# A change to a kernel

A Trainium2 kernel in raw Bass for eight cores. Each change is traced through the code before it is run; then its result is given, and at the end why.

## The inputs

From the reference program:

~~~python
D_MODEL = 1024
BATCH = 1
SEQ = 512
DEPTH = 1
CHUNK = 64
Q_BLOCK = 128
DSA_WIDTH = D_MODEL // 2
DSA_HEAD_DIM = 64
DSA_HEADS = DSA_WIDTH // DSA_HEAD_DIM
IDX_HEADS = 8
IDX_DIM = 64
TOPK_MAX = 256
HG_WIDTH = D_MODEL - DSA_WIDTH
HG_DK = 128
HG_HEADS = HG_WIDTH // HG_DK
HG_DV = HG_WIDTH // HG_HEADS
D_FF = ((8 * D_MODEL // 3 + 255) // 256) * 256
ALPHA = (2.0 * DEPTH) ** 0.25
BETA = (8.0 * DEPTH) ** -0.25
LN_EPS = 1e-5
RMS_EPS = 1e-6
SPLIT_SIZES = (DSA_WIDTH, DSA_WIDTH, DSA_WIDTH, IDX_HEADS * IDX_DIM, IDX_DIM, IDX_HEADS,
               HG_HEADS * HG_DK, HG_HEADS * HG_DK, HG_WIDTH, HG_WIDTH)
D_PROJ = sum(SPLIT_SIZES)
kernel_name = "hybrid_dsa_hgrn2_deepnorm_block"
_drawn_inputs = setup_inputs
def setup_inputs(seed: int = 0) -> dict:
    key = jax.random.key(seed)
    keys = jax.random.split(key, 16)
    f32 = jnp.float32
    x = jax.random.normal(keys[0], (BATCH, SEQ, D_MODEL), f32)
    col_scale = []
    for j, s in enumerate(SPLIT_SIZES):
        col_scale.append(jnp.full((s,), BETA if j in (2, 8) else 1.0, f32))
    col_scale = jnp.concatenate(col_scale)
    w_in = jax.random.normal(keys[1], (DEPTH, D_MODEL, D_PROJ), f32) * (D_MODEL ** -0.5) * col_scale
    w_out = jax.random.normal(keys[2], (DEPTH, D_MODEL, D_MODEL), f32) * (D_MODEL ** -0.5) * BETA
    hg_lb_logits = 0.1 * jax.random.normal(keys[3], (DEPTH + 1, HG_HEADS * HG_DK), f32)
    hg_norm_g = 1.0 + 0.02 * jax.random.normal(keys[4], (DEPTH, HG_WIDTH), f32)
    ln1_g = 1.0 + 0.02 * jax.random.normal(keys[5], (DEPTH, D_MODEL), f32)
    ln1_b = 0.02 * jax.random.normal(keys[6], (DEPTH, D_MODEL), f32)
    w_gate = jax.random.normal(keys[7], (DEPTH, D_MODEL, D_FF), f32) * (D_MODEL ** -0.5) * BETA
    w_up = jax.random.normal(keys[8], (DEPTH, D_MODEL, D_FF), f32) * (D_MODEL ** -0.5) * BETA
    w_down = jax.random.normal(keys[9], (DEPTH, D_FF, D_MODEL), f32) * (D_FF ** -0.5) * BETA
    ln2_g = 1.0 + 0.02 * jax.random.normal(keys[10], (DEPTH, D_MODEL), f32)
    ln2_b = 0.02 * jax.random.normal(keys[11], (DEPTH, D_MODEL), f32)
    return {"x": x, "w_in": w_in, "w_out": w_out, "hg_lb_logits": hg_lb_logits,
            "hg_norm_g": hg_norm_g, "ln1_g": ln1_g, "ln1_b": ln1_b, "w_gate": w_gate,
            "w_up": w_up, "w_down": w_down, "ln2_g": ln2_g, "ln2_b": ln2_b}
def setup_inputs(seed=0):
    import zlib
    import numpy as np
    out = dict(_drawn_inputs(seed))
    spreads = {}
    factors = {'hg_lb_logits': 3.249,
     'hg_norm_g': 8.0,
     'ln1_g': 2.694,
     'ln1_b': 2.732,
     'ln2_g': 2.921,
     'ln2_b': 2.83}
    for name, (base, spread) in spreads.items():
        noise = np.random.default_rng([zlib.crc32(name.encode()), seed]).standard_normal(out[name].shape)
        drawn = base * np.exp(spread * noise) if base else spread * noise
        out[name] = __import__('jax').numpy.asarray(drawn.astype(out[name].dtype))
    for name, factor in factors.items():
        out[name] = (out[name] * factor).astype(out[name].dtype)
    return out
~~~

## The kernel

This version passes the check below. Parts that the changes do not touch are left out, as marked.

~~~python
from contextlib import ExitStack
import concourse.bass as bass
from concourse import mybir
F32 = mybir.dt.float32
F32R = mybir.dt.float32r
I32 = mybir.dt.int32
ALU = mybir.AluOpType
ACT = mybir.ActivationFunctionType
CORES = 8
P = 128
SEQ, D = 512, 1024
OWN = SEQ // CORES
PRIOR = SEQ - OWN
TILES = SEQ // P
KT = D // P
HEADS, DH = 8, 64
PAIRS = HEADS // 2
TOPK = 128
HG = 4
CH = 64
PRIOR_CHUNKS = PRIOR // CH
FF = 2816
FT = FF // P
ALPHA = 2.0 ** 0.25
LN_EPS, RMS_EPS = 1e-5, 1e-6
IDX_SCALE = (64 ** -0.5) * (8 ** -0.5)
NEG = -3.0e38
TAKEN = -3.4e38
FAR = -1.0e30
LEVELS = [32, 16, 8, 4, 2, 1]
NL = len(LEVELS)
assert OWN == CH == DH
CHUNKS = [(c, min(512, FF - c)) for c in range(0, FF, 512)]
IQ, HQ, DQ, HGATE = range(4)
OWN_COLUMNS = ((1536, 2120), (0, 3656))
OUT_TILES = [4, 5, 6, 7, 0, 1, 2, 3]
FFN_TILES = [0, 1, 4, 5, 2, 3, 6, 7]
def ffn_tiles(c):
    return 2 * 512 // CHUNKS[c][1]
SLABS = ([("in", "ik", 2048, 72)]
# ... lines 41 to 49 left out
NS = len(SLABS)
NDOWN = FT // 2
SPLIT = [n for n, s in enumerate(SLABS) if s[0] in ("in", "x")]
OWN_SLABS = [n for n, s in enumerate(SLABS) if s[0] == "own"]
VALUE0 = SLABS.index(("value", 3144, 0))
OUT0 = SLABS.index(("out", 0))
DOWN0 = SLABS.index(("down", 0))
FFN_SLABS = [[n for n, s in enumerate(SLABS) if s[:2] == ("ffn", c)] for c in range(len(CHUNKS))]
RING = 11
DECAYED, LOGITS, TURNED = "decayed", "logits", "turned"
USED = list(range(NS))
FREED = [(s, None) for s in range(RING)]
# ... lines 62 to 71 left out
PLACES = RING + 8
def slot_of(n):
    return FREED[n][0]
def loaded(n):
    return 16 * sum(1 for m in range(n + 1) if slot_of(m) == slot_of(n))
UNITS = [(k, u, SLABS[n][1]) for k, n in enumerate(SPLIT) for u in range(2 if SLABS[n][3] == 256 else 1)]
OF_KIND = {kind: [j for j, v in enumerate(UNITS) if v[2] == kind] for _, _, kind in UNITS}
NU = len(UNITS)
IK_BANK, IW_BANK = 4, 5
MIX_BANK, DOWN_BANK = 5, 6
FIRST = [(0, 1), (1, 2), (2, 4), (4, 6), (6, 8)]
PIECE_OF = [i for i, (a, b) in enumerate(FIRST) for _ in range(a, b)]
X1T_BANK = (7, 4, 2, 3)
AT_BANK = [2 * (h // 4) + h % 2 for h in range(HEADS)]
AT_HALF = [(0, 1, 1, 0)[h % 4] for h in range(HEADS)]
def slab_arrays(w_in, w_out, w_gate, w_up, w_down):
    import numpy as np
    rows = {"in": w_in[0].reshape(KT, P, -1), "out": w_out[0].reshape(KT, P, -1), "gate": w_gate[0].reshape(KT, P, -1),
            "up": w_up[0].reshape(KT, P, -1), "down": w_down[0].reshape(FT, P, -1)}
    made = {"in": [], "ik": [], "out": [], "ffn": [], "down": []}
    def beside(a, b):
        return np.stack([a, b], axis=1).transpose(2, 0, 1, 3).reshape(P, -1)
    for s in SLABS:
# ... lines 95 to 114 left out
def array_of(n):
    def name(m):
        kind = SLABS[m][0]
        return "ik" if SLABS[m][1] == "ik" else "in" if kind in ("own", "value") else kind
    return name(n), sum(1 for m in range(n) if name(m) == name(n))
def build(nc, first, x_own, absent, columns, ln1_g, ln1_b, ln2_g, ln2_b, slabs, out):
    with ExitStack() as ctx:
        def sem(name):
            return ctx.enter_context(nc.semaphore(name))
        top = [16512]
        def at(name, shape, dt, offset):
            return nc.alloc_sbuf_tensor_at(name, shape, dt, offset=offset)
        def keep(name, shape, dt=F32):
            size = 4
            for s in shape[1:]:
                size *= s
            t = at(name, shape, dt, top[0])
            top[0] += (size + 31) // 32 * 32
            assert top[0] <= 229344, (name, top[0])
            return t
        ctx.enter_context(nc.sbuf_tensor("arena", [P, 52000], F32))
        ident = keep("ident", [P, P])
        level_mask = keep("level_mask", [P, NL, CH // 2], I32)
        dist = keep("dist", [P, SEQ])
        gone = keep("gone", [P, SEQ])
        neg_slope = keep("neg_slope", [P, PAIRS])
# ... lines 141 to 150 left out
        rsum = keep("rsum", [P, PAIRS])
        rinv = keep("rinv", [P, PAIRS])
        chunk_sum = keep("chunk_sum", [P, HG, PRIOR_CHUNKS])
        stats = keep("stats", [P, 2, 2, 6])
        moments = keep("moments", [P, 2, 2])
        rstd = keep("rstd", [P, 2])
        eps_ln = keep("eps_ln", [P, 1])
# ... lines 158 to 174 left out
        GT = keep("GT", [P, HG, SEQ])
# ... lines 176 to 194 left out
        AT = keep("AT", [P, TILES, HG, OWN])
# ... lines 196 to 198 left out
        hgT = keep("hgT", [P, HG, OWN])
        aT = keep("aT", [P, PAIRS, OWN])
# ... lines 201 to 208 left out
        E = at("E", [P, NL, HG, OWN], F32, yT_at)
# ... lines 210 to 215 left out
        x1 = at("x1", [P, 512], F32, hq_at + 2048)
        o_n = at("o_n", [P, 2, P], F32, score_at)
        o_sq = at("o_sq", [P, 2, P], F32, score_at + 1024)
        x1n = at("x1n", [P, 512], F32, hq_at)
        x1T = at("x1T", [P, KT, OWN], F32, xo_at)
        g1, b1, g2, b2 = (at(t, [P, 512], F32, w_hi_at + 8192 + 2048 * i) for i, t in enumerate(("g1", "b1", "g2", "b2")))
        silu_n = at("silu_n", [P, 2, 512], F32, v_at)
        h_n = at("h_n", [P, 2, 512], F32, v_at + 4096)
        hT = at("hT", [P, FT, OWN], F32, kk_at)
        more = [at(f"more{i}", [P, 2048], F32, offset) for i, offset in enumerate(
            [G_at, kT_at, yT_at, bm_at] + [xT_at + 8192 * i for i in range(4)])]
        ps = ctx.enter_context(nc.psum_tensor("ps", [P, 8, 512], F32))
# ... lines 228 to 230 left out
        small_loaded, gone_loaded, res_loaded, par_loaded = (
            sem(s) for s in ("small_loaded", "gone_loaded", "res_loaded", "par_loaded"))
        hf_done, hf_out, iw_done = sem("hf_done"), sem("hf_out"), sem("iw_done")
        hi_done, lo_done, slab_used = sem("hi_done"), sem("lo_done"), sem("slab_used")
        const_step, ident_ready, consts_ready = sem("const_step"), sem("ident_ready"), sem("consts_ready")
        xT_hi_done, xT_lo_done, xo_ready = (sem(s) for s in ("xT_hi_done", "xT_lo_done", "xo_ready"))
        unit_done, unit_out = sem("unit_done"), sem("unit_out")
        own_copied, own_ps, own_out = sem("own_copied"), sem("own_ps"), sem("own_out")
# ... lines 239 to 254 left out
        hg_scaled, r_step = sem("hg_scaled"), sem("r_step")
        qk_done, masked, exp_done, rinv_done, normed = (
            sem(s) for s in ("qk_done", "masked", "exp_done", "rinv_done", "normed"))
        pT_done, pT_out, pv_done, aT_out = sem("pT_done"), sem("pT_out"), sem("pv_done"), sem("aT_out")
        res_step, ln_step, ln_norm = sem("res_step"), sem("ln_step"), sem("ln_norm")
        stats_done, stats_spread = sem("stats_done"), sem("stats_spread")
        x1T_ps, x1T_act, x1T_dve, x1_step = sem("x1T_ps"), sem("x1T_act"), sem("x1T_dve"), sem("x1_step")
        silu_done, h_done, h_ps, hT_out = (sem(s) for s in ("silu_done", "h_done", "h_ps", "hT_out"))
        last_step, stored = sem("last_step"), sem("stored")
        block = ctx.enter_context(nc.Block())
        def raw(n):
            s = slot_of(n)
            return ring[:, s, :] if s < RING else more[s - RING][:]
        def wait_slab(eng, n):
            eng.wait_ge(slab_loaded[slot_of(n)], loaded(n))
        def wait_used(eng, n):
            if n == SPLIT[0]:
                eng.wait_ge(iw_done, 1)
            elif n in SPLIT:
                eng.wait_ge(unit_done, sum(1 for k, _, _ in UNITS if SPLIT[k] <= n))
            else:
                eng.wait_ge(slab_used, sum(1 for m in range(n + 1) if m not in SPLIT))
        def ik_raw(n):
            return raw(n)[:, 0:KT * 72].rearrange("p (k c) -> p k c", c=72)[:, :, 0:DH]
        def ik_parts(w):
            v = w.rearrange("p (k c) -> p k c", c=P)
            return v[:, :, 0:DH], v[:, :, DH:P]
        def unit_bank(j):
            return IK_BANK if UNITS[j][2] == "ik" else j % 2
        def blocks(t, m):
            v = t.rearrange("p h (b t) -> p (h b) t", t=2 * m)
            return v[:, :, 0:m], v[:, :, m:2 * m]
        @block.sync
        def _(sp):
            def load(n):
                before = FREED[n][1]
                if before == DECAYED:
                    sp.wait_ge(kd_mul, 1)
                elif before == LOGITS:
                    sp.wait_ge(qk_done, 2)
                elif before == TURNED:
                    sp.wait_ge(pT_done, PAIRS)
                elif before is not None:
                    wait_used(sp, before)
                name, row = array_of(n)
                size = slabs[name].shape[2]
                sp.dma_start(raw(n)[:, 0:size], slabs[name][row]).then_inc(slab_loaded[slot_of(n)], 16)
            for i, (a, b) in enumerate(FIRST):
                sp.dma_start(first_raw[:, a:b, :], first[:, a:b, :]).then_inc(first_loaded[i], 16)
            sp.dma_start(small_t[:], columns).then_inc(small_loaded, 16)
            own_rows, parameters = ([n for n, f in enumerate(FREED[:NS]) if f[1] == e] for e in (LOGITS, VALUE0 + 1))
            for n in range(OWN_SLABS[KT // 2]):
                load(n)
            sp.dma_start(gone[0:OWN, :], absent.partition_broadcast(OWN).rearrange("p a s -> p (a s)")
                         ).then_inc(gone_loaded, 16)
            for n in range(OWN_SLABS[KT // 2], own_rows[0]):
                load(n)
            for n in range(own_rows[0], parameters[0]):
                load(n)
            sp.wait_ge(unit_done, OF_KIND["y"][3] + 1)
            sp.dma_start(x1[:], x_own).then_inc(res_loaded, 16)
            for t, v in ((g1, ln1_g), (b1, ln1_b), (g2, ln2_g), (b2, ln2_b)):
                for half in range(2):
                    sp.dma_start(t[OWN * half:OWN * (half + 1), :],
                                 v[:, 512 * half:512 * (half + 1)].partition_broadcast(OWN).rearrange("p a d -> p (a d)")
                                 ).then_inc(par_loaded, 16)
            for n in range(parameters[0], NS):
                load(n)
            sp.wait_ge(last_step, 2)
            sp.dma_start(out[:, 0:256], x1[:, 0:256]).then_inc(stored, 16)
            sp.wait_ge(stored, 32)
        @block.tensor
        def _(pe):
            mm, turn = nc.tensor.matmul, nc.tensor.transpose
            def three(o, a_hi, a_lo, b_hi, b_lo, first, end):
                mm(o, a_hi, b_hi, start=first, stop=False)
                mm(o, a_hi, b_lo, start=False, stop=False)
                return mm(o, a_lo, b_hi, start=False, stop=end)
            def keep_warm(count):
                for _ in range(count):
                    mm(ps[:, 1, 0:P], ident[:], ident[:], start=True, stop=True)
            def unit(j, tiles=range(KT)):
                k, u, kind = UNITS[j]
                s = slot_of(SPLIT[k])
                pe.wait_ge(lo_done, k + 1)
                if kind == "dk":
                    pe.wait_ge(hf_out, HG)
                if j >= 2:
                    pe.wait_ge(unit_out, j - 1)
                hi, lo = w_hi[:, k % 2, :], ring_lo[:, s, :]
                if kind == "y":
                    pe.wait_ge(A_lo_done, 1)
                    for part in range(2):
                        for i in range(TILES):
                            c = slice(i * 512 + (2 * u + part) * P, i * 512 + (2 * u + part + 1) * P)
                            last = three(ps[:, j % 2, 256 * part:256 * part + 256], hi[:, c], lo[:, c],
                                         AT_hi[:, i, :], AT_lo[:, i, :], i == 0, i == TILES - 1)
                elif kind == "ik":
                    for kt in range(KT):
                        both = ik_w[:, kt * P:(kt + 1) * P]
                        mm(ps[:, IK_BANK, :], both, xT_hi[:, kt, :], start=kt == 0, stop=False)
                        last = mm(ps[:, IK_BANK, :], both, xT_lo[:, kt, :], start=False, stop=kt == KT - 1)
                elif kind == "dv":
                    for part in range(2):
                        i = 2 * u + part
                        for kt in range(KT):
                            c = slice(kt * 256, kt * 256 + 256)
                            last = three(ps[:, j % 2, 256 * part:256 * part + 256], xT_hi[:, kt, i * P:(i + 1) * P],
                                         xT_lo[:, kt, i * P:(i + 1) * P], hi[:, c], lo[:, c], kt == 0, kt == KT - 1)
                else:
                    for kt in tiles:
                        c = slice((2 * kt + u) * P, (2 * kt + u + 1) * P)
                        last = three(ps[:, j % 2, :], hi[:, c], lo[:, c], xT_hi[:, kt, :], xT_lo[:, kt, :],
                                     kt == 0, kt == KT - 1)
                if KT - 1 in tiles:
                    last.then_inc(unit_done, 1)
# ... lines 371 to 387 left out
            def index_weights():
                wait_slab(pe, SPLIT[0])
                pe.wait_ge(xo_ready, 1)
                for kt in range(KT):
                    last = mm(ps[0:OWN, IW_BANK, 0:8], xo[:, kt, :], raw(SPLIT[0])[:, kt * 72 + DH:kt * 72 + 72],
                              start=kt == 0, stop=kt == KT - 1)
                last.then_inc(iw_done, 1)
            def beside(o_bank, n, cols, rows, first, end):
                wait_slab(pe, n)
                for kk, stationary in enumerate(rows):
                    for half in range(2):
                        last = mm(ps[OWN * half:OWN * (half + 1), o_bank, 0:cols], stationary,
                                  raw(n)[:, (2 * kk + half) * cols:(2 * kk + half + 1) * cols],
                                  start=first and kk == 0, stop=end and kk == len(rows) - 1)
                last.then_inc(slab_used, 1)
            def own_products(p, parts=range(KT // 2)):
                pe.wait_ge(xo_ready, 1)
                if p:
                    pe.wait_ge(own_copied, p)
                else:
                    pe.wait_ge(hf_out, HG)
                for i in parts:
                    beside(2, OWN_SLABS[p * KT // 2 + i], 512, [xo[:, kt, :] for kt in (2 * i, 2 * i + 1)],
                           i == 0, i == KT // 2 - 1)
            def own_turned(p):
                pe.wait_ge(own_copied, p + 1)
                if p:
                    pe.wait_ge(own_out, HQ + 1)
                for g in range(4):
                    last = turn(ps[:, 3, g * P:(g + 1) * P], own_n[:, g * P:(g + 1) * P], ident[:])
                last.then_inc(own_ps, 1)
            def four_heads(keys, h0, done):
                for h in range(h0, h0 + 4):
                    a, b = DH * (h % 2), OWN * AT_HALF[h]
                    last = mm(ps[b:b + OWN, 4 + AT_BANK[h], :], own_q[a:a + DH, h // 2, :], keys(a, h // 2),
                              start=True, stop=True)
                last.then_inc(done, 1)
            def index():
                pe.wait_ge(iq_step, 5)
                pe.wait_ge(ik_lo_done, 1)
                pe.wait_ge(iw_ready, 1)
                for g in range(PAIRS):
                    two = iq_parts[:, g, :, :]
                    mm(ps[:, 4 + g, :], two, ik_hi[:], start=True, stop=False)
                    mm(ps[:, 4 + g, :], two, ik_lo[:], start=False, stop=True).then_inc(idx_done, 1)
            def prior_scores():
                pe.wait_ge(kd_mul, 1)
                pe.wait_ge(qg_mul, 1)
                pe.wait_ge(acc_done, PAIRS)
                for i in range(TILES):
                    rows = min(P, PRIOR - P * i)
                    for h in range(HG):
                        c = 256 * (i % 2) + OWN * h
                        last = mm(ps[0:rows, 4 + i // 2, c:c + OWN], kkT[:, h, P * i:P * i + rows], qgT[:, h, :],
                                  start=True, stop=True)
                last.then_inc(prior_ps, 1)
            def levels():
# ... lines 445 to 449 left out
                for l, m in enumerate(LEVELS):
                    bank, c = (6, 256 + 128 * l) if l < 2 else (7, 128 * (l - 2))
                    for h in range(HG):
                        X = E[:, l, h, :]
# ... lines 454 to 471 left out
            def turn_values():
                pe.wait_ge(o_normed, 2)
                for g in range(2):
                    last = turn(ps[:, 6, 256 + g * P:256 + (g + 1) * P], o_n[:, g, :], ident[:])
                last.then_inc(o_turned, 1)
            def logits():
                pe.wait_ge(own_out, DQ + 1)
                pe.wait_ge(unit_out, OF_KIND["dk"][3] + 1)
                pe.wait_ge(prior_out, 1)
                pe.wait_ge(A_step, 1 + NL)
                for h0 in (0, 4):
                    four_heads(lambda a, g: kT[a:a + DH, g, :], h0, qk_done)
            def turn_p(g):
                pe.wait_ge(normed, g + 1)
                if g >= 2:
                    pe.wait_ge(pT_out, g - 1)
                for j in range(TILES):
                    last = turn(ps[:, 2 + g % 2, j * P:(j + 1) * P], probs[:, g, j * P:(j + 1) * P], ident[:])
                last.then_inc(pT_done, 1)
            def weighted_values(g):
                pe.wait_ge(pT_out, 2 * (g // 2) + 2)
                bank = 4 if g < 2 else 7
                pe.wait_ge(masked, 1 if g < 2 else PAIRS)
                pe.wait_ge(unit_out, OF_KIND["dv"][1 if g < 2 else 3] + 1)
                for j in range(TILES):
                    for h in (2 * g, 2 * g + 1):
                        b, q = OWN * (h % 2), OWN * AT_HALF[h]
                        last = mm(ps[b:b + OWN, bank, (g % 2) * OWN:(g % 2 + 1) * OWN], vN[:, j, h * DH:(h + 1) * DH],
                                  pT[:, AT_BANK[h], j, q:q + OWN], start=(j == 0), stop=(j == TILES - 1))
                last.then_inc(pv_done, 1)
            def mix(i):
                if i == 0:
                    pe.wait_ge(masked, PAIRS)
                    pe.wait_ge(r_step, 1)
                if i >= 2:
                    pe.wait_ge(aT_out, i - 1)
                beside(MIX_BANK, OUT0 + i, 512, [(hgT if i < 2 else aT)[:, kt % 4, :] for kt in OUT_TILES[2 * i:2 * i + 2]],
                       i == 0, i == KT // 2 - 1)
            pe.wait_ge(ident_ready, 1)
            keep_warm(7)
            dk, dv, y = (OF_KIND[kind] for kind in ("dk", "dv", "y"))
# ... lines 513 to 537 left out
            turn_p(3)
            weighted_values(0)
            weighted_values(1)
            unit(dv[3])
            mix(0)
            weighted_values(2)
            weighted_values(3)
# ... lines 545 to 548 left out
            for k in range(4):
                if k % 2 == 0:
                    pe.wait_ge(ln_norm, k // 2 + 1)
                turn(ps[:, X1T_BANK[k], 0:P], x1n[:, k * P:(k + 1) * P], ident[:]).then_inc(x1T_ps, 1)
            def ffn(c):
                if c >= 2:
                    pe.wait_ge(h_done, c - 1)
                n, slabs_of = ffn_tiles(c), FFN_SLABS[c]
                for i, m in enumerate(slabs_of):
                    tiles = FFN_TILES[n * i:n * i + n]
                    if c == 0:
                        pe.wait_ge(x1T_act, i + 1)
                        pe.wait_ge(x1T_dve, i + 1)
                    beside(c % 2, m, CHUNKS[c][1], [x1T[:, kt, :] for kt in tiles], i == 0, i == len(slabs_of) - 1)
            def turn_hidden(c):
                pe.wait_ge(h_done, c + 1)
                if c >= 2:
                    pe.wait_ge(hT_out, c - 1)
                for b in range(CHUNKS[c][1] // P):
                    last = turn(ps[:, 4 + c % 2, OWN * b:OWN * (b + 1)], h_n[OWN:P, c % 2, b * P:(b + 1) * P],
                                ident[OWN:P, OWN:P])
                last.then_inc(h_ps, 1)
            for c in range(len(CHUNKS)):
                ffn(c)
                if c:
                    turn_hidden(c - 1)
            for q in range(NDOWN):
                if q == 1:
                    turn_hidden(len(CHUNKS) - 1)
                pe.wait_ge(hT_out, (2 * q + 1) // 4 + 1)
                beside(DOWN_BANK, DOWN0 + q, 512, [hT[:, f, :] for f in (2 * q, 2 * q + 1)], q == 0, q == NDOWN - 1)
        @block.scalar
        def _(act):
            def cp(o, i, scale=1.0):
                return nc.scalar.activation(o, i, ACT.Copy, scale=scale)
            def split_hi(k):
                n = SPLIT[k]
                wait_slab(act, n)
                if k >= 3:
                    wait_used(act, SPLIT[k - 2])
                elif k:
                    act.wait_ge(hf_done, HG)
                if SLABS[n][1] == "ik":
                    ins = cp(ik_parts(ik_w[:])[0], ik_raw(n))
                else:
                    ins = cp(w_hi[:, k % 2, :], raw(n))
                ins.then_inc(hi_done, 1)
            for i, (a, b) in enumerate(FIRST):
                act.wait_ge(first_loaded[i], 16)
                cp(hf_hi[:, a:b, :], hf_raw[:, a:b, :]).then_inc(first_hi, 1)
                for kt in range(a, b):
                    cp(xT_hi[:, kt, :], x_raw[:, kt, :]).then_inc(xT_hi_done, 1)
            split_hi(0)
            act.wait_ge(lb_step, 2)
            nc.scalar.activation(lb_e[:], lb_e[:], ACT.Exp).then_inc(lb_exp, 1)
            def out_of(j):
                k, u, kind = UNITS[j]
                act.wait_ge(unit_done, j + 1)
                g = OF_KIND[kind].index(j)
                src = ps[:, unit_bank(j), :]
                if kind == "ik":
                    cp(ik2[0:OWN, :], src[0:OWN, :])
                    cp(half_sum[0:OWN, :], src[OWN:P, :]).then_inc(unit_out, 1)
                elif kind == "dk":
                    cp(kT[:, g, :], src).then_inc(unit_out, 1)
                elif kind == "dv":
                    c = 256 * (g // 2)
                    if g == 0:
                        act.wait_ge(mask_ready, 1)
                    cp(vN[:, 2 * u:2 * u + 2, c:c + 256], src.rearrange("p (i f) -> p i f", i=2)).then_inc(unit_out, 1)
                else:
                    cp(yT[:, 2 * g:2 * g + 2, :], src.rearrange("p (i f) -> p i f", i=2)).then_inc(unit_out, 1)
            def own_copy(p):
                wait_used(act, OWN_SLABS[(p + 1) * KT // 2 - 1])
                if p:
                    act.wait_ge(own_ps, p)
                cp(own_n[:], ps[:, 2, :]).then_inc(own_copied, 1)
            def turned_of(which):
                return ps[:, 3, :].rearrange("p (g k q) -> p g k q", k=2, q=OWN)[:, :, which % 2, :]
            def to_heads(p, scale):
                act.wait_ge(own_ps, p // 2 + 1)
                if p == DQ:
                    act.wait_ge(idx_done, PAIRS)
                cp(own_q[:], turned_of(p), scale).then_inc(own_out, 1)
            def exps(g):
                act.wait_ge(masked, g + 1)
                nc.scalar.activation(probs[:, g, :], probs[:, g, :], ACT.Exp, bias=nmax[:, g:g + 1], scale=-1.0,
                                     accum_out=rsum[:, g:g + 1]).then_inc(exp_done, 1)
            def turned_p(g):
                act.wait_ge(pT_done, g + 1)
                cp(pT[:, g, :, :].rearrange("p j q -> p (j q)"), ps[:, 2 + g % 2, :]).then_inc(pT_out, 1)
            dk, dv, y = (OF_KIND[kind] for kind in ("dk", "dv", "y"))
            for h in range(HG):
# ... lines 642 to 648 left out
            act.wait_ge(ik_ready, 2)
            cp(ik_hi[:], ik2[:]).then_inc(ik_hi_done, 1)
            split_hi(1)
            for h in range(HG):
# ... lines 653 to 656 left out
            to_heads(IQ, 1.0)
            cp(hqT[:], turned_of(HQ)).then_inc(own_out, 1)
            split_hi(2)
            out_of(dk[1])
# ... lines 661 to 690 left out
            act.wait_ge(mask_ready, 2)
            cp(gone[OWN:P, :], gone[0:OWN, :]).then_inc(mask_spread, 1)
            out_of(y[0])
            exps(0)
# ... lines 695 to 712 left out
            out_of(dv[2])
            turned_p(2)
            turned_p(3)
            out_of(dv[3])
            for part in range(2):
                act.wait_ge(pv_done, 2 * part + 2)
                cp(aT[:, 2 * part:2 * part + 2, :].rearrange("p g q -> p (g q)"), ps[:, (4, 7)[part], 0:128]
                   ).then_inc(aT_out, 1)
            def load_table(function):
                nc.scalar.activation(warm[:], eps_ln[:], function)
            def root(s):
                act.wait_ge(ln_step, 2 * s + 1)
                nc.scalar.activation(rstd[:, s:s + 1], moments[:, s, 1:2], ACT.Sqrt, bias=eps_ln[:, 0:1]
                                     ).then_inc(ln_root, 1)
            def spread_stats(s):
                act.wait_ge(stats_done, s + 1)
                cp(stats[0:OWN, s, 1, :], stats[OWN:P, s, 0, :]).then_inc(stats_spread, 1)
            load_table(ACT.Sqrt)
            spread_stats(0)
            root(0)
# ... lines 733 to 739 left out
            def silu(c):
                w = CHUNKS[c][1]
                wait_used(act, FFN_SLABS[c][-1])
                if c >= 2:
                    act.wait_ge(h_done, c - 1)
                nc.scalar.activation(silu_n[OWN:P, c % 2, 0:w], ps[0:OWN, c % 2, 0:w], ACT.Silu).then_inc(silu_done, 1)
            def hidden_out(c):
                f, nb = CHUNKS[c][0] // P, CHUNKS[c][1] // P
                act.wait_ge(h_ps, c + 1)
                cp(hT[:, f:f + nb, :].rearrange("p f q -> p (f q)"), ps[:, 4 + c % 2, 0:OWN * nb]).then_inc(hT_out, 1)
            for c in range(len(CHUNKS)):
                silu(c)
                if c:
                    hidden_out(c - 1)
            hidden_out(len(CHUNKS) - 1)
            load_table(ACT.Sqrt)
            spread_stats(1)
            root(1)
            act.wait_ge(last_step, 3)
            act.dma_start(out[:, 256:512], x1[:, 256:512]).then_inc(stored, 16)
        @block.vector
        def _(dve):
            V = nc.vector
            def split_lo(k):
                n = SPLIT[k]
                dve.wait_ge(hi_done, k + 1)
                if SLABS[n][1] == "ik":
                    hi, lo = ik_parts(ik_w[:])
                    V.tensor_tensor(lo, ik_raw(n), hi.bitcast(F32), ALU.subtract).then_inc(lo_done, 1)
                    return
                V.tensor_tensor(ring_lo[:, slot_of(n), :], raw(n), w_hi[:, k % 2, :].bitcast(F32), ALU.subtract
                                ).then_inc(lo_done, 1)
            V.memset(eps_ln[:], LN_EPS)
            V.memset(eps_rms[:], RMS_EPS)
            for h in range(HEADS):
                V.memset(neg_slope[OWN * AT_HALF[h]:OWN * AT_HALF[h] + OWN, AT_BANK[h]:AT_BANK[h] + 1], -(2.0 ** -(h + 1)))
            for i, (a, b) in enumerate(FIRST):
# ... lines 777 to 786 left out
            dve.wait_ge(lb_step, 1)
            V.tensor_tensor(lb_e[:], lb_l, lb_m[:].unsqueeze(1).broadcast_to([P, 2, HG]), ALU.subtract).then_inc(lb_step, 1)
            dve.wait_ge(lb_exp, 1)
            V.tensor_tensor(lb_m[:], lb_e[:, 0, :], lb_e[:, 1, :], ALU.add).then_inc(lb_step, 1)
            dve.wait_ge(lb_step, 3)
            V.reciprocal(lb_m[:], lb_m[:]).then_inc(lb_step, 1)
            dve.wait_ge(lb_step, 4)
            V.tensor_tensor(lb[:], lb_e[:, 0, :], lb_m[:], ALU.mult).then_inc(lb_step, 1)
            dve.wait_ge(lb_step, 5)
            V.tensor_scalar(one_lb[:], lb[:], -1.0, 1.0, ALU.mult, ALU.add).then_inc(lb_step, 1)
            dve.wait_ge(unit_out, OF_KIND["ik"][0] + 1)
            V.tensor_tensor(ik2[OWN:P, :], ik2[0:OWN, :], half_sum[0:OWN, :], ALU.add).then_inc(ik_ready, 1)
            dve.wait_ge(ik_ready, 1)
            V.tensor_tensor(ik2[0:OWN, :], ik2[0:OWN, :], half_sum[0:OWN, :], ALU.add).then_inc(ik_ready, 1)
            dve.wait_ge(ik_hi_done, 1)
            V.tensor_tensor(ik_lo[:], ik2[:], ik_hi[:].bitcast(F32), ALU.subtract).then_inc(ik_lo_done, 1)
# ... lines 803 to 862 left out
            def low_scores():
                dve.wait_ge(A_hi_done, 1)
                V.tensor_tensor(AT_lo[:], AT[:].rearrange("p i h t -> p i (h t)"), AT_hi[:].bitcast(F32), ALU.subtract
                                ).then_inc(A_lo_done, 1)
            taken = [0]
            def select_keys(count):
                for t in range(taken[0], min(taken[0] + count, TOPK // 4)):
                    dve.wait_ge(topk_step, t + 2)
                    if t % 2 == 0:
                        V.max(out=top8[0:OWN, :], in_=score[0:OWN, :]).then_inc(topk_step, 1)
                    else:
                        V.match_replace(out=score[0:OWN, :], in_to_replace=top8[0:OWN, :], in_values=score[0:OWN, :],
                                        imm_value=TAKEN).then_inc(topk_step, 1)
                taken[0] += count
# ... lines 877 to 887 left out
            dve.wait_ge(bias_ready, 1)
            V.tensor_tensor(gone[0:OWN, :], score[0:OWN, :], gone[0:OWN, :], ALU.add).then_inc(mask_ready, 1)
            dve.wait_ge(mask_spread, 1)
            for g in range(PAIRS):
                V.scalar_tensor_tensor(out=probs[:, g, :], in0=dist[:], scalar=neg_slope[:, g:g + 1], in1=gone[:],
                                       op0=ALU.mult, op1=ALU.add).then_inc(bias_ready, 1)
            split_lo(5)
            for g in range(PAIRS):
                dve.wait_ge(qk_done, g // 2 + 1)
                dve.wait_ge(bias_ready, 2 + g)
                V.tensor_tensor_reduce(out=probs[:, g, :], in0=ps[:, 4 + g, :], in1=probs[:, g, :], scale=-1.0,
                                       scalar=3.0e38, op0=ALU.add, op1=ALU.min, accum_out=nmax[:, g:g + 1]
                                       ).then_inc(masked, 1)
            for g in range(PAIRS):
                dve.wait_ge(exp_done, g + 1)
                V.reciprocal(rinv[:, g:g + 1], rsum[:, g:g + 1]).then_inc(rinv_done, 1)
                dve.wait_ge(rinv_done, g + 1)
                V.tensor_scalar(probs[:, g, :], probs[:, g, :], rinv[:, g:g + 1], None, ALU.mult).then_inc(normed, 1)
            split_lo(6)
            dve.wait_ge(rms_done, 1)
# ... lines 908 to 911 left out
            dve.wait_ge(hg_scaled, HG)
            V.tensor_tensor(hgT[:].rearrange("p h t -> p (h t)"), ps[:, 6, 256:512],
                            hgT[:].rearrange("p h t -> p (h t)"), ALU.mult).then_inc(r_step, 1)
            def residual(s):
                wait_used(dve, (OUT0 + KT // 2, NS)[s] - 1)
                V.scalar_tensor_tensor(out=x1[:], in0=x1[:], scalar=ALPHA, in1=ps[:, (MIX_BANK, DOWN_BANK)[s], :],
                                       op0=ALU.mult, op1=ALU.add).then_inc(res_step, 1)
                dve.wait_ge(res_step, s + 1)
                V.bn_stats(out=stats[:, s, 0, :], in_=x1[:]).then_inc(stats_done, 1)
                dve.wait_ge(stats_done, s + 1)
                V.tensor_copy(stats[OWN:P, s, 1, :], stats[0:OWN, s, 0, :]).then_inc(stats_spread, 1)
                dve.wait_ge(stats_spread, 2 * s + 2)
                V.bn_aggr(out=moments[:, s, :], in_=stats[:, s, :, :]).then_inc(ln_step, 1)
            def scale_of(s):
                dve.wait_ge(ln_root, s + 1)
                V.reciprocal(rstd[:, s:s + 1], rstd[:, s:s + 1]).then_inc(ln_step, 1)
                dve.wait_ge(ln_step, 2 * s + 2)
            dve.wait_ge(res_loaded, 16)
            residual(0)
            scale_of(0)
            for half in range(2):
                cols = slice(256 * half, 256 * (half + 1))
                V.tensor_scalar(x1n[:, cols], x1[:, cols], moments[:, 0, 0:1], rstd[:, 0:1], ALU.subtract, ALU.mult
                                ).then_inc(ln_norm, 1)
            for k in (1, 3):
                dve.wait_ge(x1T_ps, k + 1)
                for half in range(2):
                    kt = k + 4 * half
                    V.tensor_scalar(x1T[:, kt, :], ps[:, X1T_BANK[k], OWN * half:OWN * (half + 1)], g1_t[:, kt:kt + 1],
                                    b1_t[:, kt:kt + 1], ALU.mult, ALU.add).then_inc(x1T_dve, 1)
            for c in range(len(CHUNKS)):
                w = CHUNKS[c][1]
                dve.wait_ge(silu_done, c + 1)
                if c >= 2:
                    dve.wait_ge(h_ps, c - 1)
                V.tensor_tensor(h_n[OWN:P, c % 2, 0:w], ps[OWN:P, c % 2, 0:w], silu_n[OWN:P, c % 2, 0:w], ALU.mult
                                ).then_inc(h_done, 1)
            dve.wait_ge(x1_step, 2)
            residual(1)
            dve.wait_ge(par_loaded, 128)
            dve.wait_ge(ln_step, 3)
            V.scalar_tensor_tensor(out=x1[:], in0=x1[:], scalar=moments[:, 1, 0:1], in1=g2[:], op0=ALU.subtract,
                                   op1=ALU.mult).then_inc(last_step, 1)
            scale_of(1)
            dve.wait_ge(last_step, 1)
            for half in range(2):
                cols = slice(256 * half, 256 * (half + 1))
                V.scalar_tensor_tensor(out=x1[:, cols], in0=x1[:, cols], scalar=rstd[:, 1:2], in1=b2[:, cols],
                                       op0=ALU.mult, op1=ALU.add).then_inc(last_step, 1)
        @block.gpsimd
        def _(pool):
            g = nc.gpsimd
            n = [0]
            def then(ins):
                n[0] += 1
                ins.then_inc(const_step, 1)
                pool.wait_ge(const_step, n[0])
            then(g.memset(ident[:], 0.0))
            g.affine_select(out=ident[:], in_=ident[:], compare_op=ALU.not_equal, fill=1.0, base=0,
                            pattern=[[-1, P]], channel_multiplier=1).then_inc(ident_ready, 1)
            g.memset(AT[:], 0.0)
            then(g.memset(keep_state[:], 1.0))
# ... lines 974 to 1032 left out
def kernel(x, w_in, w_out, hg_lb_logits, hg_norm_g, ln1_g, ln1_b, w_gate, w_up, w_down, ln2_g, ln2_b):
# ... lines 1034 to 1039 left out
    rows = dict(in_ln1_g=ln1_g, in_ln1_b=ln1_b, in_ln2_g=ln2_g, in_ln2_b=ln2_b)
# ... lines 1041 to 1054 left out
    given = {k: nc.dram_tensor(k, v.shape, mybir.dt.from_np(v.dtype), kind="ExternalInput").ap()
             for k, v in cores[0].items()}
    out = nc.dram_tensor("out_y", (P, 512), F32, kind="ExternalOutput").ap()
# ... lines 1058 to 1062 left out
~~~

## The check

Each version is built for the chip and then run in the instruction-level simulator with its race detector on. The run must end, and the outputs must be finite and agree with the reference within bounds. A version can fail by a data race, a semaphore race, a deadlock, NaN or inf, wrong values, a read of memory that it has not written, or a refusal by the build. The simulator fills memory that was never written with NaN and refuses most reads of bytes that still belong to an earlier tile. The race detector takes semaphore waits and drains, with what follows from them, as order. Queue order serves between TensorE's matmuls and transposes, except in the row-tile case below; on another engine it does not order a compute instruction's write after an earlier compute instruction's read, whatever the distance. It also counts as data races, when nothing orders them, two engines on one PSUM bank and 32-partition quadrant, reads included; two matmuls from different row tiles of one tiling mode into one bank and quadrant; and two Pool instructions in which different Q7 cores both read or both write the same 16 partitions, the cores being counted from each operand's start partition. A wait on an engine's compute instruction covers its earlier compute instructions. Most reads of SBUF or PSUM bytes last written under another tensor's name are refused, padding included.

## Change 1, to the kernel above

~~~diff
--- before.py
+++ after.py
@@ -78,7 +78,7 @@
 OF_KIND = {kind: [j for j, v in enumerate(UNITS) if v[2] == kind] for _, _, kind in UNITS}
 NU = len(UNITS)
 IK_BANK, IW_BANK = 4, 5
-MIX_BANK, DOWN_BANK = 5, 6
+SUM_BANK = (5, 6)
 FIRST = [(0, 1), (1, 2), (2, 4), (4, 6), (6, 8)]
 PIECE_OF = [i for i, (a, b) in enumerate(FIRST) for _ in range(a, b)]
 X1T_BANK = (7, 4, 2, 3)
@@ -134,6 +134,7 @@
             return t
         ctx.enter_context(nc.sbuf_tensor("arena", [P, 52000], F32))
         ident = keep("ident", [P, P])
+        ident_r = keep("ident_r", [P, P], F32R)
         level_mask = keep("level_mask", [P, NL, CH // 2], I32)
         dist = keep("dist", [P, SEQ])
         gone = keep("gone", [P, SEQ])
@@ -151,7 +152,7 @@
         rsum = keep("rsum", [P, PAIRS])
         rinv = keep("rinv", [P, PAIRS])
         chunk_sum = keep("chunk_sum", [P, HG, PRIOR_CHUNKS])
-        stats = keep("stats", [P, 2, 2, 6])
+        stats = keep("stats", [P, 2, 4, 6])
         moments = keep("moments", [P, 2, 2])
         rstd = keep("rstd", [P, 2])
         eps_ln = keep("eps_ln", [P, 1])
@@ -232,7 +233,8 @@
             sem(s) for s in ("small_loaded", "gone_loaded", "res_loaded", "par_loaded"))
         hf_done, hf_out, iw_done = sem("hf_done"), sem("hf_out"), sem("iw_done")
         hi_done, lo_done, slab_used = sem("hi_done"), sem("lo_done"), sem("slab_used")
-        const_step, ident_ready, consts_ready = sem("const_step"), sem("ident_ready"), sem("consts_ready")
+        const_step, ident_ready, ident_r_ready, consts_ready = (
+            sem(s) for s in ("const_step", "ident_ready", "ident_r_ready", "consts_ready"))
         xT_hi_done, xT_lo_done, xo_ready = (sem(s) for s in ("xT_hi_done", "xT_lo_done", "xo_ready"))
         unit_done, unit_out = sem("unit_done"), sem("unit_out")
         own_copied, own_ps, own_out = sem("own_copied"), sem("own_ps"), sem("own_out")
@@ -256,7 +258,7 @@
         qk_done, masked, exp_done, rinv_done, normed = (
             sem(s) for s in ("qk_done", "masked", "exp_done", "rinv_done", "normed"))
         pT_done, pT_out, pv_done, aT_out = sem("pT_done"), sem("pT_out"), sem("pv_done"), sem("aT_out")
-        res_step, ln_step, ln_norm = sem("res_step"), sem("ln_step"), sem("ln_norm")
+        sums_open, seeded, sum_half, ln_step, ln_norm = (sem(s) for s in ("sums_open", "seeded", "sum_half", "ln_step", "ln_norm"))
         stats_done, stats_spread = sem("stats_done"), sem("stats_spread")
         x1T_ps, x1T_act, x1T_dve, x1_step = sem("x1T_ps"), sem("x1T_act"), sem("x1T_dve"), sem("x1_step")
         silu_done, h_done, h_ps, hT_out = (sem(s) for s in ("silu_done", "h_done", "h_ps", "hT_out"))
@@ -320,7 +322,7 @@
                                  ).then_inc(par_loaded, 16)
             for n in range(parameters[0], NS):
                 load(n)
-            sp.wait_ge(last_step, 2)
+            sp.wait_ge(last_step, 3)
             sp.dma_start(out[:, 0:256], x1[:, 0:256]).then_inc(stored, 16)
             sp.wait_ge(stored, 32)
         @block.tensor
@@ -499,14 +501,36 @@
                         last = mm(ps[b:b + OWN, bank, (g % 2) * OWN:(g % 2 + 1) * OWN], vN[:, j, h * DH:(h + 1) * DH],
                                   pT[:, AT_BANK[h], j, q:q + OWN], start=(j == 0), stop=(j == TILES - 1))
                 last.then_inc(pv_done, 1)
+            def open_sums(s):
+                if s:
+                    pe.wait_ge(ln_norm, 2)
+                else:
+                    pe.wait_ge(ident_r_ready, 1)
+                    pe.wait_ge(masked, PAIRS)
+                    pe.wait_ge(r_step, 1)
+                for part in range(2):
+                    one = ident_r[:]
+                    mm(ps[:, SUM_BANK[part], 0:256].rearrange("p (a b) -> p a b", b=P), one,
+                       one.unsqueeze(1).broadcast_to([P, 2, P]), start=True, stop=False).then_inc(sums_open, 1)
+            def sums(n, rows, end):
+                wait_slab(pe, n)
+                for part in range(2):
+                    for kk, stationary in enumerate(rows):
+                        for half in range(2):
+                            a = (2 * kk + half) * 512 + 256 * part
+                            last = mm(ps[OWN * half:OWN * (half + 1), SUM_BANK[part], 0:256], stationary, raw(n)[:, a:a + 256],
+                                      start=False, stop=end and kk == len(rows) - 1)
+                    if end and part == 0:
+                        last.then_inc(sum_half, 1)
+                last.then_inc(slab_used, 1)
             def mix(i):
                 if i == 0:
+                    pe.wait_ge(seeded, 1)
                     pe.wait_ge(masked, PAIRS)
                     pe.wait_ge(r_step, 1)
                 if i >= 2:
                     pe.wait_ge(aT_out, i - 1)
-                beside(MIX_BANK, OUT0 + i, 512, [(hgT if i < 2 else aT)[:, kt % 4, :] for kt in OUT_TILES[2 * i:2 * i + 2]],
-                       i == 0, i == KT // 2 - 1)
+                sums(OUT0 + i, [(hgT if i < 2 else aT)[:, kt % 4, :] for kt in OUT_TILES[2 * i:2 * i + 2]], i == KT // 2 - 1)
             pe.wait_ge(ident_ready, 1)
             keep_warm(7)
             dk, dv, y = (OF_KIND[kind] for kind in ("dk", "dv", "y"))
@@ -538,6 +562,7 @@
             turn_p(3)
             weighted_values(0)
             weighted_values(1)
+            open_sums(0)
             unit(dv[3])
             mix(0)
             weighted_values(2)
@@ -572,11 +597,15 @@
                 ffn(c)
                 if c:
                     turn_hidden(c - 1)
+                else:
+                    open_sums(1)
             for q in range(NDOWN):
+                if q == 0:
+                    pe.wait_ge(seeded, 2)
                 if q == 1:
                     turn_hidden(len(CHUNKS) - 1)
                 pe.wait_ge(hT_out, (2 * q + 1) // 4 + 1)
-                beside(DOWN_BANK, DOWN0 + q, 512, [hT[:, f, :] for f in (2 * q, 2 * q + 1)], q == 0, q == NDOWN - 1)
+                sums(DOWN0 + q, [hT[:, f, :] for f in (2 * q, 2 * q + 1)], q == NDOWN - 1)
         @block.scalar
         def _(act):
             def cp(o, i, scale=1.0):
@@ -630,6 +659,15 @@
                 if p == DQ:
                     act.wait_ge(idx_done, PAIRS)
                 cp(own_q[:], turned_of(p), scale).then_inc(own_out, 1)
+            def seed(s):
+                act.wait_ge(sums_open, 2 * s + 2)
+                if s:
+                    act.wait_ge(x1_step, 2)
+                else:
+                    act.wait_ge(res_loaded, 16)
+                for part in range(2):
+                    last = cp(ps[:, SUM_BANK[part], 0:256], x1[:, 256 * part:256 * (part + 1)], ALPHA)
+                last.then_inc(seeded, 1)
             def exps(g):
                 act.wait_ge(masked, g + 1)
                 nc.scalar.activation(probs[:, g, :], probs[:, g, :], ACT.Exp, bias=nmax[:, g:g + 1], scale=-1.0,
@@ -713,6 +751,7 @@
             out_of(dv[2])
             turned_p(2)
             turned_p(3)
+            seed(0)
             out_of(dv[3])
             for part in range(2):
                 act.wait_ge(pv_done, 2 * part + 2)
@@ -725,8 +764,8 @@
                 nc.scalar.activation(rstd[:, s:s + 1], moments[:, s, 1:2], ACT.Sqrt, bias=eps_ln[:, 0:1]
                                      ).then_inc(ln_root, 1)
             def spread_stats(s):
-                act.wait_ge(stats_done, s + 1)
-                cp(stats[0:OWN, s, 1, :], stats[OWN:P, s, 0, :]).then_inc(stats_spread, 1)
+                act.wait_ge(stats_done, 2 * s + 2)
+                cp(stats[0:OWN, s, 2:4, :], stats[OWN:P, s, 0:2, :]).then_inc(stats_spread, 1)
             load_table(ACT.Sqrt)
             spread_stats(0)
             root(0)
@@ -751,11 +790,13 @@
                 silu(c)
                 if c:
                     hidden_out(c - 1)
+                if c == 1:
+                    seed(1)
             hidden_out(len(CHUNKS) - 1)
             load_table(ACT.Sqrt)
             spread_stats(1)
             root(1)
-            act.wait_ge(last_step, 3)
+            act.wait_ge(last_step, 4)
             act.dma_start(out[:, 256:512], x1[:, 256:512]).then_inc(stored, 16)
         @block.vector
         def _(dve):
@@ -770,6 +811,8 @@
                 V.tensor_tensor(ring_lo[:, slot_of(n), :], raw(n), w_hi[:, k % 2, :].bitcast(F32), ALU.subtract
                                 ).then_inc(lo_done, 1)
             V.memset(eps_ln[:], LN_EPS)
+            dve.wait_ge(ident_ready, 1)
+            V.tensor_copy(ident_r[:], ident[:]).then_inc(ident_r_ready, 1)
             V.memset(eps_rms[:], RMS_EPS)
             for h in range(HEADS):
                 V.memset(neg_slope[OWN * AT_HALF[h]:OWN * AT_HALF[h] + OWN, AT_BANK[h]:AT_BANK[h] + 1], -(2.0 ** -(h + 1)))
@@ -912,26 +955,26 @@
             dve.wait_ge(hg_scaled, HG)
             V.tensor_tensor(hgT[:].rearrange("p h t -> p (h t)"), ps[:, 6, 256:512],
                             hgT[:].rearrange("p h t -> p (h t)"), ALU.mult).then_inc(r_step, 1)
-            def residual(s):
-                wait_used(dve, (OUT0 + KT // 2, NS)[s] - 1)
-                V.scalar_tensor_tensor(out=x1[:], in0=x1[:], scalar=ALPHA, in1=ps[:, (MIX_BANK, DOWN_BANK)[s], :],
-                                       op0=ALU.mult, op1=ALU.add).then_inc(res_step, 1)
-                dve.wait_ge(res_step, s + 1)
-                V.bn_stats(out=stats[:, s, 0, :], in_=x1[:]).then_inc(stats_done, 1)
-                dve.wait_ge(stats_done, s + 1)
-                V.tensor_copy(stats[OWN:P, s, 1, :], stats[0:OWN, s, 0, :]).then_inc(stats_spread, 1)
+            def moments_of(s):
+                for half in range(2):
+                    if half:
+                        wait_used(dve, (OUT0 + KT // 2, NS)[s] - 1)
+                    else:
+                        dve.wait_ge(sum_half, s + 1)
+                    V.bn_stats(out=stats[:, s, half, :], in_=ps[:, SUM_BANK[half], 0:256]).then_inc(stats_done, 1)
+                dve.wait_ge(stats_done, 2 * s + 2)
+                V.tensor_copy(stats[OWN:P, s, 2:4, :], stats[0:OWN, s, 0:2, :]).then_inc(stats_spread, 1)
                 dve.wait_ge(stats_spread, 2 * s + 2)
                 V.bn_aggr(out=moments[:, s, :], in_=stats[:, s, :, :]).then_inc(ln_step, 1)
             def scale_of(s):
                 dve.wait_ge(ln_root, s + 1)
                 V.reciprocal(rstd[:, s:s + 1], rstd[:, s:s + 1]).then_inc(ln_step, 1)
                 dve.wait_ge(ln_step, 2 * s + 2)
-            dve.wait_ge(res_loaded, 16)
-            residual(0)
+            moments_of(0)
             scale_of(0)
             for half in range(2):
                 cols = slice(256 * half, 256 * (half + 1))
-                V.tensor_scalar(x1n[:, cols], x1[:, cols], moments[:, 0, 0:1], rstd[:, 0:1], ALU.subtract, ALU.mult
+                V.tensor_scalar(x1n[:, cols], ps[:, SUM_BANK[half], 0:256], moments[:, 0, 0:1], rstd[:, 0:1], ALU.subtract, ALU.mult
                                 ).then_inc(ln_norm, 1)
             for k in (1, 3):
                 dve.wait_ge(x1T_ps, k + 1)
@@ -946,14 +989,15 @@
                     dve.wait_ge(h_ps, c - 1)
                 V.tensor_tensor(h_n[OWN:P, c % 2, 0:w], ps[OWN:P, c % 2, 0:w], silu_n[OWN:P, c % 2, 0:w], ALU.mult
                                 ).then_inc(h_done, 1)
-            dve.wait_ge(x1_step, 2)
-            residual(1)
+            moments_of(1)
             dve.wait_ge(par_loaded, 128)
             dve.wait_ge(ln_step, 3)
-            V.scalar_tensor_tensor(out=x1[:], in0=x1[:], scalar=moments[:, 1, 0:1], in1=g2[:], op0=ALU.subtract,
-                                   op1=ALU.mult).then_inc(last_step, 1)
+            for half in range(2):
+                cols = slice(256 * half, 256 * (half + 1))
+                V.scalar_tensor_tensor(out=x1[:, cols], in0=ps[:, SUM_BANK[half], 0:256], scalar=moments[:, 1, 0:1],
+                                       in1=g2[:, cols], op0=ALU.subtract, op1=ALU.mult).then_inc(last_step, 1)
             scale_of(1)
-            dve.wait_ge(last_step, 1)
+            dve.wait_ge(last_step, 2)
             for half in range(2):
                 cols = slice(256 * half, 256 * (half + 1))
                 V.scalar_tensor_tensor(out=x1[:, cols], in0=x1[:, cols], scalar=rstd[:, 1:2], in1=b2[:, cols],
~~~

### Trace

1. The diff in order.
- `SUM_BANK = (5, 6)` replaces `MIX_BANK`, `DOWN_BANK`.
- `ident_r` (512 bytes, F32R) is added; `stats` grows from 96 to 192 bytes.
- Semaphores `ident_r_ready`, `sums_open`, `seeded` and `sum_half` arrive; `res_step` goes.
- SP waits `last_step` 3, ACT 4.
- PE: `open_sums` writes banks 5 and 6, columns 0:256. `sums` replaces `beside` for the mix and down products. `open_sums(0)` stands before `unit(dv[3])`, `open_sums(1)` after `ffn(0)`, and `seeded` waits are added.
- ACT: `seed(s)` writes ALPHA*x1 into both banks, at s=0 after `turned_p(3)` and at s=1 after `hidden_out(0)`. `spread_stats` copies two records.
- DVE: copy to `ident_r`; `moments_of` replaces `residual`; `x1n` and the last layer norm read PSUM.

2. Space and operands. Growth is 512 + 96 = 608 bytes; the total cannot be formed from the printed lines. `ident_r` is written by `V.tensor_copy(ident_r[:], ident[:])` after `ident_ready` 1, and PE waits `ident_r_ready` 1. The opening output is [128, 2, 128], 256 fp32 columns inside one bank, and the moving operand broadcasts to the same shape. ACT writes fp32 into PSUM, and DVE takes one PSUM tensor input per instruction. These are legal.

3. Does the seed survive accumulation at s=0? `start=True` clears the bank's bits and sets those of columns 0:256 on all four quadrants. The Trainium skill's PSUM page states that an engine write leaves the bits alone and that a matmul without the first flag adds where the bit is set. So each `start=False` product adds to ALPHA*x1. Between `open_sums(0)` and `mix(0)`, PE issues `unit(dv[3])` in bank 0 or 1; `weighted_values(2)` and `(3)` use bank 7. Nothing printed touches 5 or 6 in that interval. Earlier readers of those banks are covered by `masked` 4 and `r_step` 1.

4. Can `seed(0)` deadlock? ACT waits `sums_open` 2 and `res_loaded` 16. PE reaches `open_sums(0)` after `weighted_values(1)`. Its `r_step` wait needs `hg_scaled`, and no increment of that stands between `out_of(dv[2])` and `seed(0)`; the old `mix(0)` also needed it before `pv_done` could reach 4. `unit(dv[3])` needs the output of dv[2], already copied, so it does not depend on `seed(0)`. The x1 load needs `unit_done` through y[3], which the unit-by-unit `unit_out` waits place before dv[3]. SP's preceding loads depend partly on left-out `FREED` lines. No cycle is visible.

5. The statistics. In the last slab, part 0 finishes bank 5 and increments `sum_half`; part 1 then finishes bank 6 and increments `slab_used`. DVE reads bank 5 after the first and bank 6 after the second, so the collision does not arise. `stats_done` reaches 2 at s=0 and 4 at s=1, matching `2 * s + 2` on both engines. `stats_spread` reaches 2 and 4. Four records of 256 values each give the 1024-wide moments on both partition halves.

6. Removed waits. `dve.wait_ge(x1_step, 2)` is now reached through ACT: `seed(1)` waits for it, PE waits `seeded` 2 before q=0, and DVE waits on PE's results. `dve.wait_ge(res_loaded, 16)` is replaced in the same manner by `seed(0)`. The two first-stage increments give `last_step` 2 and the final halves 3 and 4, which fit the output waits.

7. What uses bank 5 between `open_sums(1)` and the down products? `CHUNKS` has six entries, five of 512 and one of 256. `turn_hidden`, unchanged, writes `ps[:, 4 + c % 2, OWN * b:OWN * (b + 1)]`.
- c=0: bank 4, columns 0:256.
- c=1: bank 5, columns 0:256.
- c=3: bank 5, columns 0:256.
- c=5: bank 5, columns 0:128, called at q=1 in the middle of the down accumulation.
Formerly bank 5 was free here because `DOWN_BANK` was 6. Now `SUM_BANK[0]` is 5, the same bytes as the seeded residual.

8. Is `turn_hidden(1)` ordered with `seed(1)`? PE order is `ffn(0)`, `open_sums(1)`, `ffn(1)`, `turn_hidden(0)`, `ffn(2)`, `turn_hidden(1)`. Its waits are:
- `ffn(2)`: `h_done` 1 and its slabs;
- `turn_hidden(1)`: `h_done` 2, and no `hT_out` wait since c is below 2.
`h_done` 2 comes from DVE after `silu_done` 2. On ACT the trip c=1 is `silu(1)`, `hidden_out(0)`, `seed(1)`, so `silu_done` 2 precedes the seed and covers only what ACT did through `silu(1)`. PE's only wait on `seeded` 2 is at q=0, after `turn_hidden(4)`. In the other direction, `seed(1)` waits `sums_open` 4 and `x1_step` 2. The first covers PE only through `open_sums(1)`; `x1_step` is produced in left-out lines, and even if it held the seed later it would not follow the `h_done`-gated transposes by any printed wait. Thus ACT's write of bank 5, columns 0:256, and PE's transposes into the same columns and all quadrants are unordered.

9. Can a later wait close it? `turn_hidden(2)` waits `hT_out` 1, from `hidden_out(0)`, still before `seed(1)`. `turn_hidden(3)` waits `hT_out` 2, from `hidden_out(1)`, which follows the seed on ACT, but that is after the c=1 conflict. So nothing repairs the pair in step 8.

10. What would the numbers be if timing were lucky? `turn_hidden(3)` certainly follows the seed and replaces bank 5's columns 0:256 with transposed hidden values. The down products would add onto those, and `turn_hidden(5)` at q=1 would replace columns 0:128 again. The output is wrong on every schedule. At q=0 PE also writes bank 5 while ACT may be reading it in `hidden_out(3)`: the `hT_out` 1 wait at q=0 does not cover that read, a second race.

11. Weighing. The first layer norm's path closes. The second opens its sum in a bank that the odd hidden transposes still own. The unordered ACT and PE writes to bank 5 at c=1 are met before any output exists to compare, so the expected first report is a data race; step 10's overwrites lie behind it.

Verdict before the run: it fails with a data race (chance of passing: 3 in 100).

### Result

The version failed with a data race.

~~~text
PsumBankConflict: PSUM bank conflict (core 0): PE WRITE(ps) and the earlier Activation WRITE(ps) both use PSUM bank 5, partitions 0-31, and nothing orders them: the earlier instruction is Activation instruction #93 and engine PE is only synchronized with Activation instructions through #91.
Prior Instruction I-1589 : ACT Activation wait:S[x1_step]>=2 out=[dt.float32@ps_set+2560:[[4096, 128], [1, 256]]] in=[dt.float32@x1_111_set:[[512, 128], [1, 256]], 0, 1.189207115002721, 0] func=ActivationFunctionType.Copy 
Current Instruction I-1210 :  PE Matmult wait:S[h_done]>=2 out=[dt.float32@ps_set+2560:[[4096, 128], [1, 64]]] in=[dt.float32@ident_49_set+8256:[[128, 64], [1, 64]], dt.float32@h_n_121_set+66048:[[1024, 64], [1, 128]]] start_tensor_calc=True stop_tensor_calc=True is_transpose=True tile_size=(64, 128) tile_position=(64, 0) 
~~~

## Trying a fix

Step 8 found this fault. Activation #93 is `seed(1)` writing bank 5; PE's I-1210 is `turn_hidden(1)`, with `h_done` at 2. PE knows ACT only through #91. A repair must move the transposes and `hidden_out` off the sums' banks; waits alone would leave step 10's overwrites.

~~~diff
--- before.py
+++ after.py
@@ -591,5 +591,5 @@
                     pe.wait_ge(hT_out, c - 1)
                 for b in range(CHUNKS[c][1] // P):
-                    last = turn(ps[:, 4 + c % 2, OWN * b:OWN * (b + 1)], h_n[OWN:P, c % 2, b * P:(b + 1) * P],
+                    last = turn(ps[:, 2 + c % 2, OWN * b:OWN * (b + 1)], h_n[OWN:P, c % 2, b * P:(b + 1) * P],
                                 ident[OWN:P, OWN:P])
                 last.then_inc(h_ps, 1)
@@ -786,5 +786,5 @@
                 f, nb = CHUNKS[c][0] // P, CHUNKS[c][1] // P
                 act.wait_ge(h_ps, c + 1)
-                cp(hT[:, f:f + nb, :].rearrange("p f q -> p (f q)"), ps[:, 4 + c % 2, 0:OWN * nb]).then_inc(hT_out, 1)
+                cp(hT[:, f:f + nb, :].rearrange("p f q -> p (f q)"), ps[:, 2 + c % 2, 0:OWN * nb]).then_inc(hT_out, 1)
             for c in range(len(CHUNKS)):
                 silu(c)
~~~

Banks 2 and 3 last held x1T transposes, whose readers `ffn(0)` covers by `x1T_act` 4 and `x1T_dve` 4, likely all of them. The products keep banks 0 and 1, the sums 5 and 6. `hT_out` still orders reuse of each hidden bank. No count or space changes. The remaining risk is a left-out reader of bank 2, or a fault in the second layer norm that the race hid; both look small. Chance of passing: 90 in 100.

The patched version passed the check.

The pass confirms that the second sum keeps its seed once the odd hidden tiles leave bank 5; the patched version was not run on a chip. The patch cures the fault and gives up no printed overlap. The move of even tiles from bank 4 was not tested alone. "A repair must move the transposes" is false: the second sum could have taken banks 2 and 3 instead. Bank 2's cover was partly guessed from left-out lines, as "likely" admits.

## Why change 1 failed

The rule comes from the check and the Trainium skill's PSUM page: two engines on one bank and quadrant need an order between them, whichever bytes they touch. Before the change `DOWN_BANK` was 6, so in this phase the down sum left bank 5 to the odd transposes. A chip would be harmed: that page describes a collision error and dropped writes, and the c=3 transposes destroy the seed on every schedule (not run).

The trace in hindsight. The forecast was right. Steps 7 and 8 decided it.

Step 4 is false in "needs the output of dv[2]". With j = dv[3], the wait `unit_out` j-1 covers outputs through unit j-2, while dv[2] is j-1. Its load order also rested on left-out lines.

Step 10 is false in "The down products would add onto those". Each transpose clears the whole bank's bits, so after c=3 only columns 192:256 are set; columns 0:192 are overwritten.

The result settles step 8's doubt about `x1_step`: the wait for it does not order the pair. Step 10's second race, `hidden_out(3)` against q=0, and its overwrites are absent from the patched version, where the hidden tiles use banks 2 and 3.

To carry over. When an accumulation gains a PSUM bank or is opened earlier, list every read and write of that bank by any engine until the sum's last read, including unchanged lines that compute the bank, such as `4 + c % 2`, and check both ordering and surviving contents.
